# A change to a kernel

A Trainium2 kernel in raw Bass. Each change is traced through the code before it is run; then its result is given, and at the end why.

## The inputs

From the reference program:

~~~python
D_MODEL = 1024
BATCH = 1
SEQ = 256
DEPTH = 2
N_A_LAYERS = DEPTH // 2
N_B_LAYERS = DEPTH - N_A_LAYERS
MLSTM_HEADS = 4
MLSTM_INNER = 2 * D_MODEL
MLSTM_HEAD_DIM = MLSTM_INNER // MLSTM_HEADS
CONV_WIDTH = 4
MLSTM_CHUNK = 128
ATTN_HEADS = 16
ATTN_HEAD_DIM = D_MODEL // ATTN_HEADS
MOBA_BLOCK = 256
MOBA_TOPK = 3
MOBA_QCHUNK = 32
N_EXPERTS = 16
N_GROUPS = 4
EXPERTS_PER_GROUP = N_EXPERTS // N_GROUPS
MOE_TOPK = 2
D_FF_EXPERT = 512
MOE_ROW_BLOCK = 256
DEEPNORM_ALPHA = (2.0 * DEPTH) ** 0.25
DEEPNORM_BETA = (8.0 * DEPTH) ** -0.25
LN_EPS = 1e-5
N_MOD_PER_LAYER = 6
D_FF = 2816
FFN_RESID = 0.5
EPS = 1e-6
GM_WIDTH = 512
GM_GROUPS = 4
GM_GROUP_DIM = GM_WIDTH // GM_GROUPS
GM_CHUNK = 128
MLA_HEADS = 8
MLA_Q_RANK = 384
MLA_KV_RANK = 256
MLA_NOPE = 64
MLA_ROPE = 32
MLA_QK_DIM = MLA_NOPE + MLA_ROPE
MLA_V = 64
MLA_WIDTH = MLA_HEADS * MLA_V
ROPE_THETA = 10000.0
Q_BLOCK = 128
SSD_HEADS = 8
SSD_HEAD_DIM = 64
SSD_INNER = SSD_HEADS * SSD_HEAD_DIM
SSD_GROUPS = 2
def setup_inputs(seed=0):
    out = dict(first_inputs(seed))
    for name, value in second_inputs(seed + 1).items():
        if name != "x":
            out[name + "_2"] = value
    return out
def setup_inputs(seed=0):
    import zlib
    import numpy as np
    out = dict(_drawn_inputs(seed))
    spreads = {}
    factors = {'a_gn_g': 8.0,
     'a_skip': 8.0,
     'gm_v_norm_2': 7.39,
     'mla_q_norm_2': 8.0,
     'mla_kv_norm_2': 5.56,
     'mla_q_gain_2': 8.0,
     'mla_k_gain_2': 8.0,
     'ssd_conv_b_2': 3.019}
    for name, (base, spread) in spreads.items():
        noise = np.random.default_rng([zlib.crc32(name.encode()), seed]).standard_normal(out[name].shape)
        drawn = base * np.exp(spread * noise) if base else spread * noise
        out[name] = __import__('jax').numpy.asarray(drawn.astype(out[name].dtype))
    for name, factor in factors.items():
        out[name] = (out[name] * factor).astype(out[name].dtype)
    return out
~~~

## The kernel

This version passes the check below. Parts that the changes do not touch are left out, as marked.

~~~python
from contextlib import ExitStack
import numpy as np
import concourse.bass as bass
from concourse import mybir
F32 = mybir.dt.float32
F32R = mybir.dt.float32r
I32 = mybir.dt.int32
ALU = mybir.AluOpType
ACT = mybir.ActivationFunctionType
AX = mybir.AxisListType
P = 128
T = 256
TT = T // P
D = 1024
DC = D // P
DEPTH = 2
ALPHA = float(np.float32((2.0 * DEPTH) ** 0.25))
# ... lines 18 to 22 left out
DIC = DI // P
DH = DI // NH
DHC = DH // P
CONV = 4
PAD = CONV - 1
AH = 16
AD = D // AH
NE = 16
# ... lines 31 to 51 left out
O_XBC = O_Z + SI
O_DT = O_XBC + XBC
O_G = O_DT + SH
# ... lines 55 to 61 stand in the diff
HB = 128
SLOTS = 64
PAIRS = NE // 2
PAIR_UNITS = 6
PAIR_LOOP = (1, PAIRS // 2 - 1)
PAIR_STEPS = ("g", "u", "xg0", "xg1", "hT", "S", "d0", "d1")
LAST_STEPS = ("g", "u", "hT", "S", "d0", "d1")
BODY = 4
# ... lines 70 to 76 stand in the diff
    [("conv_w2", 64), ("conv_b2", 16)],
]
SOURCES = {"b_ada": "b_ada", "c": "c", "kvn": "mla_kv_norm_2", "ln_g": "ln_g", "ln_b": "ln_b", "conv_w": "a_conv_w",
# ... lines 80 to 82 left out
class Signal:
    def __init__(self, sem):
        self.sem, self.seen = sem, {}
    def upto(self, who, n=1):
        self.seen[who] = self.seen.get(who, 0) + n
        return self.seen[who]
def build(nc, A, out):
    ctx = ExitStack()
    with ctx:
        def sb(name, shape, dt=F32):
            return ctx.enter_context(nc.sbuf_tensor(name, shape, dt))
        def sem(name):
            return ctx.enter_context(nc.semaphore(name))
        wring = sb("wring", [P, WSLOTS, WCOLS])
        X = sb("X", [P, DC, T])
        H = sb("H", [P, DC, T])
        with nc.sbuf_tensor("H2", [P, DC, T], F32) as H2:
# ... lines 100 to 103 left out
        pcol = sb("pcol", [P, 4, P])
        ident = sb("ident", [P, P])
        ones = sb("ones", [P, P])
        upper = sb("upper", [P, TT, T])
        neg_st = sb("neg_st", [P, TT, T])
        neg_qk = sb("neg_qk", [P, TT, T])
        alibi = sb("alibi", [P, TT, T])
# ... lines 111 to 116 stand in the diff
        wr = sb("wr", [P, DC, NE])
        wif = sb("wif", [P, DIC, 2 * NH])
        bif = sb("bif", [NH, 2])
        brb = sb("brb", [P, NE])
        dtb = sb("dtb", [P, DEPTH, SH])
        alb = sb("alb", [P, DEPTH, SH])
        dsk = sb("dsk", [P, DEPTH, SI // P])
# ... lines 124 to 132 left out
        nrm = sb("nrm", [P, 2, T])
        sm = sb("sm", [P, 540])
        with nc.sbuf_tensor("arena", [P, 18904], F32) as arena:
# ... lines 136 to 151 left out
        bank = [ctx.enter_context(nc.psum_tensor(f"bank{i}", [P, 512], F32)) for i in range(4)]
# ... lines 153 to 163 left out
        col = {}
        for t, rows in enumerate(TABLE):
# ... lines 166 to 169 left out
        def vec(name, i):
            t, r = col[name]
            return pcol[:, t, r + i:r + i + 1]
        def mod(layer, s, which, k):
            i = ((layer * 2 + s) * 3 + which) * DC + k
            return mods[:, i:i + 1]
        def kvmod(which, k):
            i = DEPTH * 6 * DC + which * DC + k
            return mods[:, i:i + 1]
        w_landed = [sem(f"w_landed{i}") for i in range(WSLOTS)]
# ... lines 180 to 186 stand in the diff
        pool_steps = sem("pool_steps")
        act_steps = sem("act_steps")
# ... lines 189 to 191 left out
        h_ready = Signal(sem("h_ready"))
        h2_ready = Signal(sem("h2_ready"))
        x_ready = Signal(sem("x_ready"))
        sum_ready = Signal(sem("sum_ready"))
# ... lines 196 to 199 left out
        pad_cleared = Signal(sem("pad_cleared"))
# ... lines 201 to 215 left out
        h_hi_ready = Signal(sem("h_hi_ready"))
        h_lo_ready = Signal(sem("h_lo_ready"))
# ... lines 218 to 223 stand in the diff
        slots_ready = sem("slots_ready")
        gated_ready = sem("gated_ready")
        over_summed = sem("over_summed")
        flagged = sem("flagged")
        scattered = sem("scattered")
        over_landed, over_filled, over_moved, over_up, over_silu, over_scaled, over_hid, over_down = (
            [sem(f"over_{what}{l}") for l in range(DEPTH)]
            for what in ("landed", "filled", "moved", "up", "silu", "scaled", "hid", "down"))
        down_done = Signal(sem("down_done"))
# ... lines 233 to 259 left out
        def bank_of(name):
            return bank[uses[name] % 4]
        def full(name):
            k = uses[name]
            return bank_full[k % 4], k // 4 + 1
        def drained(name):
            k = uses[name]
            return bank_drained[k % 4], k // 4 + 1
# ... lines 268 to 292 left out
        def raw_tile(phase, q):
            _, tag, k, cols, m = split[phase][1][q]
# ... lines 295 to 298 left out
        first = 0
# ... lines 300 to 308 left out
        xin = view(512, TT, D)
        xm = view(0, DIC, PAD + T)
# ... lines 311 to 373 left out
        def _(pe):
            mm = nc.tensor.matmul
            def fill(name):
                k = len(uses)
                uses[name] = k
                if k >= 4:
                    pe.wait_ge(bank_drained[k % 4], k // 4)
                return bank[k % 4]
            def filled(name, ins):
                ins.then_inc(bank_full[uses[name] % 4], 1)
# ... lines 384 to 400 left out
            def part_product(phase, q, hi, lo, fresh=False):
                first, tiles = split[phase]
                name, _, n, _, _ = tiles[q]
                b = fill(name)
                for i, (w, x) in enumerate(((wt_hi, hi), (wt_lo, hi), (wt_hi, lo))):
                    if i < 2:
                        pe.wait_ge((wt_hi_ready, wt_lo_ready)[i], first + q + 1)
                    w = part_tile(w, phase, q)
                    for k in range(n):
                        if fresh and i != 1:
                            ready = x_lo_ready if i else x_hi_ready
                            pe.wait_ge(ready.sem, ready.upto("pe"))
                        last = mm(b[:, 0:T], w[:, k, :].bitcast(F32R), x[:, k, :].bitcast(F32R),
                                  start=(i + k == 0), stop=(i == 2 and k == n - 1))
                filled(name, last)
            def split_by(phase, q):
                freed[-1] = wt_lo_ready, split[phase][0] + q + 1
            def column_sums(name, src, n, fresh=None, moved=None):
                b = fill(name)
                for k in range(n):
                    if fresh is not None:
                        pe.wait_ge(fresh.sem, fresh.upto("pe"))
                    if moved is not None:
                        pe.wait_ge(*drained(f"{moved}{k}"))
# ... lines 425 to 443 stand in the diff
                for k in range(DC):
                    g = 32 * (k % 4)
                    last = mm(b[g:g + 32, :], cT[:, k, :], w[:, k, :], start=(k < 4), stop=(k >= DC - 4),
                              skip_group_check=True)
                filled(f"ada{n}", last)
                used_by(f"ada{n}")
            def ada_turn(n):
                pe.wait_ge(*drained(f"ada{n}"))
                b = fill(f"adaT{n}")
# ... lines 453 to 463 stand in the diff
                for m in range(4):
                    product(f"w_in{4 * n + m}", w[:, :, m * P:(m + 1) * P], H, h_ready if n + m == 0 else None)
                used_by(f"w_in{4 * n + 3}")
                for a in ADA_IN[n]:
                    ada_unit(a)
                    if a > ADA_FIRST:
                        ada_turn(a - 1)
            ada_turn(ADA_UNITS - 1)
# ... lines 472 to 554 left out
            def layer_norm(tag, y=None):
                column_sums(f"{tag}.mean", X, DC, None if y else sum_ready, y)
                column_sums(f"{tag}.var", SQ, DC, squared)
            def rms_norm(tag):
                column_sums(f"{tag}.ms", SQ, DC, squared)
            def swiglu(tag):
# ... lines 561 to 577 left out
                    last.then_inc(bank_full[k % 4], 1)
                def down(i, j, first=False, final=False):
                    for ready in (w_hi_ready, w_lo_ready):
# ... lines 581 to 586 stand in the diff
                                      skip_group_check=True)
                    last.then_inc(down_done.sem, 1)
                up(0, 0, True)
                turns, rest = divmod(STEPS - 1, BODY)
                for j in range(BODY):
                    up(0, j + 1)
                    down(0, j, first=(j == 0))
# ... lines 594 to 606 left out
            def routing(l):
                b = fill(f"logits{l}")
                for i in range(TT):
                    for k in range(DC):
                        if i == 0:
                            pe.wait_ge(h_ready.sem, h_ready.upto("pe"))
# ... lines 613 to 636 left out
            def moe(l):
                for n in range(2 * TT):
                    pe.wait_ge(*drained(f"ht{l}.{n}"))
                pe.wait_ge(slots_ready, PAIRS * l + 1)
# ... lines 641 to 656 left out
                def done(i, odd, step, ins):
# ... lines 658 to 664 left out
                def pair(i, odd):
                    first, last_pair = (isinstance(i, int) and 2 * i + odd == p for p in (0, PAIRS - 1))
                    for n in range(2):
                        pe.wait_ge(*(drained(names[n]) if first else pair_drained(l, i, odd - 1, f"xg{n}")))
# ... lines 669 to 671 left out
                    if not last_pair:
                        pe.wait_ge(slots_ready, i * 2 + (PAIRS * l + odd + 2))
# ... lines 674 to 679 left out
                    done(i, odd, "hT", last)
                    pe.wait_ge(gated_ready, i * 2 + (PAIRS * l + odd + 1))
                    b = take(i, odd, "S")
                    for j in range(TT):
                        last = nc.tensor.transpose(b[:, j * P:(j + 1) * P],
                                                   slot_g[:, j, :, :].rearrange("p e s -> p (e s)"), ident[:, :])
                    done(i, odd, "S", last)
                    w = [unit(i, odd, 4 + e, FE // P, D) for e in range(2)]
                    pe.wait_ge(*pair_drained(l, i, odd, "hT"))
                    for n in range(2):
                        done(i, odd, f"d{n}", halves(take(i, odd, f"d{n}"), hidT, FE // P, w, slice(n * 512, (n + 1) * 512)))
# ... lines 691 to 696 stand in the diff
                all_pairs(pe, pair)
                for p in range(PAIRS):
                    i, odd = divmod(p, 2)
                    for step in LAST_STEPS if p == PAIRS - 1 else PAIR_STEPS:
# ... lines 701 to 954 left out
            pe.wait_ge(x_ready.sem, DC * (1 + 2 * DEPTH))
# ... lines 956 to 964 left out
        def _(act):
            f = nc.scalar.activation
            def evac(name, dst, src=None, func=ACT.Copy, last=True, **kw):
                act.wait_ge(*full(name))
                ins = f(dst, bank_of(name)[0:dst.shape[0], 0:T] if src is None else src, func, **kw)
                if last:
                    ins.then_inc(drain_sem(name), 1)
            for t, rows in enumerate(TABLE):
# ... lines 973 to 981 stand in the diff
                act.dma_start(wr[:, :, :], A["moe_w_router"].rearrange("(k p) n -> p k n", p=P)).then_inc(small_landed, 16)
                act.dma_start(brb[:, :], A["moe_b_router"].partition_broadcast(P)).then_inc(small_landed, 16)
                act.dma_start(posi[:, :], A["positions_2"].rearrange("o (i p) -> p (o i)", p=P)).then_inc(small_landed, 16)
                act.dma_start(dtb[:, :, :], A["ssd_dt_bias_2"].partition_broadcast(P)).then_inc(small_landed, 16)
                act.dma_start(alb[:, :, :], A["ssd_a_log_2"].partition_broadcast(P)).then_inc(small_landed, 16)
                act.dma_start(gmw[:, :, :, :], A["gm_w_s_2"].rearrange("l g t s -> t l g s")).then_inc(small_landed, 16)
                act.dma_start(bsb[:, :, :, :], A["gm_b_s_2"].partition_broadcast(P)).then_inc(small_landed, 16)
                act.dma_start(gainb[:, 0, :, :], A["mla_q_gain_2"].partition_broadcast(P)).then_inc(small_landed, 16)
                act.dma_start(gainb[:, 1, :, :], A["mla_k_gain_2"].partition_broadcast(P)).then_inc(small_landed, 16)
                for l in range(DEPTH):
# ... lines 992 to 997 left out
            f(cT[:, :, :], pcol[:, t, r:r + DC].unsqueeze(2).broadcast_to([P, DC, 32]), ACT.Silu).then_inc(c_ready, 1)
# ... lines 999 to 1003 left out
            def conv_silu(m, dst, bias, n):
                act.wait_ge(conv_summed.sem, conv_summed.upto("act"))
                f(dst[:, m, :], dst[:, m, :], ACT.Silu, bias=vec(bias, n)).then_inc(conv_ready.sem, 1)
            act.wait_ge(pad_cleared.sem, pad_cleared.upto("act"))
# ... lines 1008 to 1021 left out
            def softplus_tail(e, u):
                act.wait_ge(abs_ready.sem, abs_ready.upto("act"))
                f(e, e, ACT.Exp, scale=-1.0).then_inc(aexp_ready.sem, 1)
# ... lines 1025 to 1027 left out
            for h in range(NH):
# ... lines 1029 to 1034 left out
                if h == 0:
                    act.wait_ge(rows_made.sem, rows_made.upto("act"))
                    f(lrow[6], lrow[6], ACT.Exp, scale=-1.0).then_inc(emt_ready.sem, 1)
# ... lines 1038 to 1048 left out
                f(W[:, 1, P:T], W[:, 1, P:T], ACT.Exp, bias=ucol[:, NH + h:NH + h + 1]).then_inc(wexp_ready.sem, 1)
# ... lines 1050 to 1052 left out
            def high(phase, q):
                first, tiles = split[phase]
# ... lines 1055 to 1058 left out
                if q >= WBUFS:
                    act.wait_ge(*full(tiles[q - WBUFS][0]))
                f(part_tile(wt_hi, phase, q).bitcast(F32R), raw_tile(phase, q), ACT.Copy).then_inc(wt_hi_ready, 1)
            def squares(fresh, moved=None):
                for k in range(DC):
                    if moved is None:
                        act.wait_ge(fresh.sem, fresh.upto("act"))
# ... lines 1066 to 1074 stand in the diff
            def routing(l):
                act.wait_ge(*drained(f"logits{l}"))
                f(sm[:, 32:64], sm[:, 32:64], ACT.Exp).then_inc(router_exp.sem, 1)
                for n in range(2 * TT):
                    i, half = divmod(n, 2)
                    evac(f"ht{l}.{n}", Htok[:, i, half * 512:(half + 1) * 512], bank_of(f"ht{l}.{n}")[:, :])
            def moe(l):
                for n in range(2):
                    evac(f"xg{l}.{n}", XG[:, 4 * n:4 * n + 4, :].rearrange("p k s -> p (k s)"), bank_of(f"xg{l}.{n}")[:, :])
                def move(i, odd, step, dst, func=ACT.Copy):
                    act.wait_ge(*pair_full(l, i, odd, step))
                    f(dst, pair_bank(l, i, odd, step)[:, :], func).then_inc(pair_drain_sem(l, i, odd, step), 1)
# ... lines 1087 to 1107 left out
            def swiglu(tag, n):
# ... lines 1109 to 1114 left out
                def step(i, j, ahead=2):
# ... lines 1116 to 1121 left out
                    if ahead >= 1:
                        if not (isinstance(i, int) and i == j == 0):
                            act.wait_ge(down_done.sem, i * BODY + (d0 + j))
                        high(i, j + 1, 2)
                high(0, 0, 0)
                for k in range(DC):
                    act.wait_ge(h_ffn_ready.sem, h_ffn_ready.upto("act"))
                    f(h_hi[:, k, :].bitcast(F32R), H[:, k, :], ACT.Copy).then_inc(h_hi_ready.sem, 1)
# ... lines 1130 to 1142 left out
            def attention(tag, heads, o):
                def exps(h):
                    act.wait_ge(score_ready.sem, score_ready.upto("act"))
                    S, E, c = Ss[h % 2], Es[h % 3], 64 + 8 * (h % 2)
                    f(E[:, 0, 0:P], S[:, 0, 0:P], ACT.Exp, bias=sm[:, c:c + 1], accum_out=sm[:, c + 2:c + 3])
                    f(E[:, 1, :], S[:, 1, :], ACT.Exp, bias=sm[:, c + 1:c + 2], accum_out=sm[:, c + 3:c + 4]) \
                        .then_inc(prob_exp.sem, 1)
                def turned(h):
                    name = f"{tag}.p{h}"
                    evac(name, PTs[h % 2][:, 0, :], last=False)
                    evac(name, PTs[h % 2][:, 1, P:T], bank_of(name)[:, T + P:2 * T])
                for it in range(heads + 3):
                    if it < heads:
                        exps(it)
                    if 2 <= it < heads + 2:
# ... lines 1158 to 1171 stand in the diff
                for i in range(TT):
                    evac(f"bv{n}.{i}", va[:, i, n * 512:(n + 1) * 512], bank_of(f"bv{n}.{i}")[:, :])
# ... lines 1174 to 1183 stand in the diff
                rms_norm(f"mx{l}")
                t = f"m{l}."
                for m in range(3):
# ... lines 1187 to 1191 left out
                for i in range(TT):
                    evac(f"{t}kr{i}", krs[:, i, :], bank_of(f"{t}kr{i}")[:, 0:ROPE])
                act.wait_ge(pad_cleared.sem, pad_cleared.upto("act"))
# ... lines 1195 to 1205 left out
                for n, src in enumerate((Qt, Kt)):
# ... lines 1207 to 1223 left out
                    f(qkb[n], qkb[n], ACT.Sqrt, scale=1.0 / QK, bias=eps_rms[:, :]).then_inc(qkstd_ready.sem, 1)
# ... lines 1225 to 1236 left out
                f(sm[:, 80:82], sm[:, 80:82], ACT.Sqrt, scale=1.0 / GMW, bias=eps_rms[:, :]).then_inc(vsq_ready.sem, 1)
# ... lines 1238 to 1247 left out
                for h in range(SH):
                    act.wait_ge(*full(f"{t}ss{h}"))
# ... lines 1250 to 1252 left out
                    f(x_hi[:, h, :].bitcast(F32R), H[:, h, :], ACT.Copy).then_inc(x_hi_ready.sem, 1)
# ... lines 1254 to 1262 left out
                for n in range(NB):
                    for m in range(DC):
# ... lines 1265 to 1267 left out
                        if m == 0:
# ... lines 1269 to 1275 left out
                            if n:
                                act.wait_ge(*full(f"{t}br{n - 1}.{DC - 1}"))
# ... lines 1278 to 1293 left out
        def _(dve):
            v = nc.vector
            tt, ts, stt = v.tensor_tensor, v.tensor_scalar, v.scalar_tensor_tensor
            steps = [0]
            def link(ins):
                ins.then_inc(dve_steps, 1)
                steps[0] += 1
                dve.wait_ge(dve_steps, steps[0])
            def moved(name, ins):
                ins.then_inc(drain_sem(name), 1)
            def rows(ap, n):
# ... lines 1305 to 1324 stand in the diff
                moved(f"adaT{n}", v.tensor_reduce(mods[:, 4 * n:4 * n + 4], src, AX.X, ALU.add))
            def finish_ada(n0, n1):
                for n in range(n0, n1):
                    dve.wait_ge(*drained(f"adaT{n}"))
# ... lines 1329 to 1344 stand in the diff
                link(ts(X[:, :, :], X[:, :, :], ALPHA, None, ALU.mult))
            modulate(H, 0, 0, h_ready)
            scale_residual()
            def conv(src, dst, m, taps):
                link(ts(dst[:, m, :], src[:, m, 0:T], taps[0], None, ALU.mult))
                for j in range(1, CONV):
                    ins = stt(dst[:, m, :], src[:, m, j:j + T], taps[j], dst[:, m, :], ALU.mult, ALU.add)
# ... lines 1352 to 1364 left out
            def log1p_exp(e, u, d, z):
# ... lines 1366 to 1368 left out
                ts(z, d, 0.0, None, ALU.is_equal).then_inc(plus_one.sem, 1)
# ... lines 1370 to 1379 left out
            stt(lrow[7], lrow[1], -1.0, lrow[1], ALU.mult, ALU.max).then_inc(abs_ready.sem, 1)
# ... lines 1381 to 1389 left out
            def mlstm_num(h):
                dve.wait_ge(*full(f"den{h}"))
# ... lines 1392 to 1397 left out
                for a in range(2):
                    name = f"num{h}.{a}"
                    dve.wait_ge(*full(name))
                    moved(name, tt(hm[:, 2 * a:2 * a + 2, :], bank_of(name)[:, :].rearrange("p (a t) -> p a t", a=2),
                                   rows(den_s, 2), ALU.mult))
                dve.wait_ge(*full(f"gmean{h}"))
                moved(f"gmean{h}", ts(nrm[:, 1, :], bank_of(f"gmean{h}")[:, 0:T], -1.0 / DH, None, ALU.mult))
                dve.wait_ge(*drained(f"gmean{h}"))
                tt(hm, hm, rows(nrm[:, 1, :], DHC), ALU.add).then_inc(hc_ready.sem, 1)
# ... lines 1407 to 1418 left out
            for h in range(NH):
                if h > 0:
                    mlstm_num(h - 1)
                for i in range(TT):
                    dve.wait_ge(*full(f"v{h}.{i}"))
# ... lines 1424 to 1426 left out
                dve.wait_ge(*full(f"mbc{h}"))
                b, W = bank_of(f"mbc{h}"), Wm[h % 2]
                tt(W[:, 0, :], b[:, 0:T], neg_st[:, 0, :], ALU.add)
                tt(W[:, 1, P:T], b[:, P:T], neg_st[:, 1, P:T], ALU.add).then_inc(dlog_ready.sem, 1)
                moved(f"mbc{h}", v.tensor_copy(den_s, b[:, T:2 * T]))
                dve.wait_ge(*full(f"mS{h}"))
                dve.wait_ge(wexp_ready.sem, wexp_ready.upto("dve"))
                b = bank_of(f"mS{h}")
                stt(Pm[h % 2][:, 0, :], b[:, 0:T], DH ** -0.5, W[:, 0, :], ALU.mult, ALU.mult)
# ... lines 1436 to 1448 stand in the diff
                moved(f"{tag}.mean", ts(nrm[:, 1, :], bank_of(f"{tag}.mean")[:, 0:T], -1.0 / D, None, ALU.mult))
                dve.wait_ge(*drained(f"{tag}.mean"))
                for m in range(DC):
# ... lines 1452 to 1468 stand in the diff
                for k in range(DC):
                    stt(H[:, k, :], X[:, k, :], vec(gain, l * DC + k), nrm[:, 0, :], ALU.mult, ALU.mult) \
                        .then_inc(ready.sem, 1)
                dve.wait_ge(ready.sem, ready.upto("dve", DC))
            def low(phase, q):
                first, tiles = split[phase]
                if q < len(tiles):
                    dve.wait_ge(wt_hi_ready, first + q + 1)
# ... lines 1477 to 1481 left out
            def routing(l):
# ... lines 1483 to 1486 left out
                dve.wait_ge(*full(f"logits{l}"))
# ... lines 1488 to 1521 left out
                dve.wait_ge(*full(f"rank{l}"))
# ... lines 1523 to 1531 left out
            def weigh_slots(l, i, odd):
                dve.wait_ge(slots_ready, i * 2 + (PAIRS * l + odd + 1))
                tt(slot_g, slot, by_slots(gate_t, i, odd), ALU.mult).then_inc(gated_ready, 1)
            def moe(l):
# ... lines 1536 to 1540 left out
                v.tensor_reduce(sm[:, 264:265], sm[:, 232:264], AX.X, ALU.add).then_inc(over_summed, 1)
                dve.wait_ge(*full(f"over{l}"))
                moved(f"over{l}", v.tensor_copy(sm[0:1, 265:266], bank_of(f"over{l}")[0:1, 0:1]))
                dve.wait_ge(*drained(f"over{l}"))
                ts(over_flag[0:1, l:l + 1], sm[0:1, 265:266], 0.5, None, ALU.is_gt).then_inc(flagged, 1)
                def pair(i, odd):
                    last_pair = isinstance(i, int) and 2 * i + odd == PAIRS - 1
                    if not last_pair:
                        first = isinstance(i, int) and 2 * i + odd == 0
                        dve.wait_ge(*(full(f"xg{l}.1") if first else pair_full(l, i, odd - 1, "xg1")))
                        dve.wait_ge(gated_ready, i * 2 + (PAIRS * l + odd + 1))
# ... lines 1552 to 1556 left out
                    v.tensor_copy(S_e, pair_bank(l, i, odd, "S")[:, 0:T]).then_inc(pair_drain_sem(l, i, odd, "S"), 1)
                    if not last_pair:
                        weigh_slots(l, i, odd + 1)
                    dve.wait_ge(*pair_full(l, i, odd, "d0"))
# ... lines 1561 to 1567 stand in the diff
                    blocks = FE // HB
                    dve.wait_ge(over_moved[l], NE // 2 + 1)
                    with dve.Fori(0, NE) as e:
# ... lines 1571 to 1577 left out
            def swiglu(tag, n):
# ... lines 1579 to 1601 left out
                for k in range(DC):
                    dve.wait_ge(h_hi_ready.sem, h_hi_ready.upto("dve"))
                    tt(h_lo[:, k, :].bitcast(F32R), H[:, k, :], h_hi[:, k, :], ALU.subtract).then_inc(h_lo_ready.sem, 1)
# ... lines 1605 to 1616 left out
            def attention(tag, heads, score):
# ... lines 1618 to 1620 left out
                def scores(h):
                    name, c, S = f"{tag}.s{h}", 64 + 8 * (h % 2), Ss[h % 2]
                    dve.wait_ge(*full(name))
# ... lines 1624 to 1628 left out
                    ts(sm[:, c:c + 2], sm[:, c + 4:c + 6], -1.0, None, ALU.mult).then_inc(score_ready.sem, 1)
                def normed(h):
# ... lines 1631 to 1634 left out
                    ts(E[:, 1, :], E[:, 1, :], sm[:, c + 7:c + 8], None, ALU.mult).then_inc(prob_ready.sem, 1)
# ... lines 1636 to 1640 left out
            def rotary_angles():
                two_pi = 2 * np.pi
                c1 = 6.28125
# ... lines 1644 to 1649 left out
                for i in range(TT):
                    last = ts(ang[:, i * HR:(i + 1) * HR], invf[:, :], posf[:, i:i + 1], None, ALU.mult)
                link(last)
                link(ts(cs, ang, 1.0 / two_pi, magic, ALU.mult, ALU.add))
                link(ts(cs, cs, magic, None, ALU.subtract))
                for c in (c1, c2, c3):
                    link(stt(ang, cs, -c, ang, ALU.mult, ALU.add))
                lim = 3.1415925
                link(ts(sn, ang, lim, -lim, ALU.min, ALU.max))
                link(ts(cs, ang, np.pi / 2, None, ALU.add))
# ... lines 1660 to 1681 stand in the diff
            done = [0]
# ... lines 1683 to 1690 stand in the diff
                half_step(f"f1{l}")
                rms_norm(f"mx{l}", "mix", l, h_ready)
                t = f"m{l}."
                v.memset(xb[:, :, 0:PAD], 0.0).then_inc(pad_cleared.sem, 1)
                dve.wait_ge(pad_cleared.sem, pad_cleared.upto("dve"))
                x8, a8, u8 = sm[:, 128:144], sm[:, 144:160], sm[:, 160:176]
                dtv, da = sm[:, 416:432].rearrange("p (i h) -> p i h", i=TT), sm[:, 432:448].rearrange("p (i h) -> p i h", i=TT)
                for name, src, n, gain, r in (("cq", cq, 3, "qn", 0), ("ckv", ckv, 2, "kvn", 1)):
                    dve.wait_ge(*drained(f"{t}{name}ms"))
                    link(v.reciprocal(nrm[:, r, :], nrm[:, r, :]))
# ... lines 1701 to 1707 left out
                dve.wait_ge(*full(f"{t}dt"))
# ... lines 1709 to 1712 left out
                stt(a8, x8, -1.0, x8, ALU.mult, ALU.max).then_inc(abs_ready.sem, 1)
# ... lines 1714 to 1718 left out
                for n, src in enumerate((Qt, Kt)):
                    ss = sm[:, 96 + 16 * n:112 + 16 * n]
                    if n:
                        dve.wait_ge(*full(f"{t}wT"))
# ... lines 1723 to 1725 left out
                    v.tensor_reduce(ss, qksq.rearrange("p (h d) -> p h d", d=QK), AX.X, ALU.add).then_inc(qkstd_ready.sem, 1)
# ... lines 1727 to 1751 left out
                for g in range(GMG):
                    dve.wait_ge(*full(f"{t}sp{g}"))
# ... lines 1754 to 1760 left out
                for i in range(TT):
                    dve.wait_ge(*full(f"{t}xs{i}"))
# ... lines 1763 to 1765 left out
                for g in range(SG):
                    dve.wait_ge(*full(f"{t}cb{g}"))
# ... lines 1768 to 1776 left out
                def output(c):
                    name = f"{t}y{2 * c}"
                    dve.wait_ge(*full(name))
# ... lines 1780 to 1804 left out
                for n in range(NB):
# ... lines 1806 to 1812 left out
                    for m in range(DC):
                        name, gate = f"{t}br{n}.{m}", sig[n % 2][:, m, :]
                        dve.wait_ge(*full(name))
# ... lines 1816 to 1829 left out
                for m in range(DC):
                    dve.wait_ge(*full(f"{t}o{m}"))
# ... lines 1832 to 1837 left out
        def _(sp):
# ... lines 1839 to 1963 left out
        def _(pool):
            g = nc.gpsimd
            n_steps = [0]
            def link(ins):
                ins.then_inc(pool_steps, 1)
                n_steps[0] += 1
                pool.wait_ge(pool_steps, n_steps[0])
# ... lines 1971 to 2017 left out
~~~

## The check

Each version is built for the chip and then run in the instruction-level simulator with its race detector on. The run must end, and the outputs must be finite and agree with the reference within bounds. A version can fail by a data race, a semaphore race, a deadlock, NaN or inf, wrong values, a read of memory that it has not written, or a refusal by the build. The simulator fills memory that was never written with NaN and refuses most reads of bytes that still belong to an earlier tile.

## Change 1, to the kernel above

~~~diff
--- before.py
+++ after.py
@@ -55,7 +55,7 @@
 NB = 3
 WSLOTS = 4
 WCOLS = DC * (512 + SH)
-ADA_FIRST = 6
+ADA_FIRST = 4
 ADA_UNITS = (DEPTH * 6 + 2) * D // 512
 ADA_IN = [[n for n in range(ADA_FIRST, ADA_UNITS) if (n - ADA_FIRST) * 8 // (ADA_UNITS - ADA_FIRST) == i]
           for i in range(8)]
@@ -70,7 +70,7 @@
 STEPS = FF // HB
 WBUFS = 3
 TABLE = [
-    [("b_ada", 112), ("c", 8), ("kvn", 4)],
+    [("c", 8), ("b_ada", 112), ("kvn", 4)],
     [("ln_g", 32), ("ln_b", 32), ("conv_w", 64)],
     [("conv_b", 16), ("gn_g", 16), ("skip", 16), ("ffn1", 16), ("mix", 16), ("ffn2", 16), ("gmv", 8), ("ssdn", 8),
      ("qn", 6)],
@@ -111,6 +111,7 @@
         slot_no = sb("slot_no", [P, SLOTS])
         over_flag = sb("over_flag", [1, DEPTH], I32)
         mods = sb("mods", [P, 112])
+        lnv = sb("lnv", [P, 6, DC])
         gmw = sb("gmw", [P, DEPTH, GMG, P])
         bsb = sb("bsb", [P, DEPTH, GMG, P])
         gainb = sb("gainb", [P, 2, DEPTH, QK])
@@ -180,7 +181,7 @@
         bank_full = [sem(f"bank_full{i}") for i in range(4)]
         bank_drained = [sem(f"bank_drained{i}") for i in range(4)]
         consts_made = sem("consts_made")
-        rows_landed = sem("rows_landed")
+        rows_landed = [sem(f"rows_landed{t}") for t in range(len(TABLE))]
         small_landed = sem("small_landed")
         x_landed = sem("x_landed")
         out_landed = sem("out_landed")
@@ -218,6 +219,9 @@
         w_hi_ready, w_lo_ready = ([sem(f"{name}_{part}_ready") for name in ("gate", "up", "down")]
                                   for part in ("hi", "lo"))
         hid_ready = sem("hid_ready")
+        sum_done = sem("sum_done")
+        part_scattered = sem("part_scattered")
+        normed = Signal(sem("normed"))
         wt_hi_ready, wt_lo_ready = sem("wt_hi_ready"), sem("wt_lo_ready")
         x_hi_ready, x_lo_ready = Signal(sem("x_hi_ready")), Signal(sem("x_lo_ready"))
         y_hi_ready, y_lo_ready = Signal(sem("y_hi_ready")), Signal(sem("y_lo_ready"))
@@ -425,19 +429,20 @@
                     last = mm(b[:, 0:T], ones[:, :], src[:, k, :], start=(k == 0), stop=(k == n - 1))
                 filled(name, last)
             pe.wait_ge(consts_made, N_CONST)
-            pe.wait_ge(rows_landed, 16 * sum(len(r) for r in TABLE))
-            for t, rows in enumerate(TABLE):
-                n = sum(m for _, m in rows)
+            def table(t):
+                pe.wait_ge(rows_landed[t], 16 * len(TABLE[t]))
+                n = sum(m for _, m in TABLE[t])
                 b = fill(f"table{t}")
                 filled(f"table{t}", nc.tensor.transpose(b[:, 0:n], prow[0:n, t, :], ident[0:n, 0:n]))
-            pe.wait_ge(x_landed, 16)
-            for kk in range(DC // 2):
-                b = fill(f"x{kk}")
-                for k in range(2 * kk, 2 * kk + 2):
-                    for i in range(TT):
-                        o = (k % 2) * T + i * P
-                        last = nc.tensor.transpose(b[:, o:o + P], xin[:, i, k * P:(k + 1) * P], ident[:, :])
-                filled(f"x{kk}", last)
+            def turn_x():
+                pe.wait_ge(x_landed, 16)
+                for kk in range(DC // 2):
+                    b = fill(f"x{kk}")
+                    for k in range(2 * kk, 2 * kk + 2):
+                        for i in range(TT):
+                            o = (k % 2) * T + i * P
+                            last = nc.tensor.transpose(b[:, o:o + P], xin[:, i, k * P:(k + 1) * P], ident[:, :])
+                    filled(f"x{kk}", last)
             def ada_unit(n):
                 w = weights(f"ada{n}")[:, 0:DC * 512].rearrange("p (k n) -> p k n", k=DC)
                 b = fill(f"ada{n}")
@@ -453,11 +458,16 @@
                 for m in range(4):
                     last = nc.tensor.transpose(b[:, m * P:(m + 1) * P], adar[n % 2][:, m * P:(m + 1) * P], ident[:, :])
                 filled(f"adaT{n}", last)
+            table(0)
             pe.wait_ge(c_ready, 1)
             for n in range(ADA_FIRST):
                 ada_unit(n)
                 if n > 0:
                     ada_turn(n - 1)
+                if n == 1:
+                    turn_x()
+                    for t in range(1, len(TABLE)):
+                        table(t)
             ada_turn(ADA_FIRST - 1)
             for n in range(2 * DI // 512):
                 w = weights(f"a_w_in{n}")[:, 0:DC * 512].rearrange("p (k n) -> p k n", k=DC)
@@ -581,6 +591,8 @@
                         pe.wait_ge(ready[2], i * BODY + (d0 + j + 1))
                     pe.wait_ge(hid_ready, i * BODY + (d0 + j + 1))
                     for m in range(DC):
+                        if final and m:
+                            last.then_inc(sum_done, 1)
                         for n, (w, x) in enumerate(((w_hi, hid_hi), (w_lo, hid_hi), (w_hi, hid_lo))):
                             last = mm(ysum(m), r(w[:, j % 2, 2, m * P:(m + 1) * P]), r(x[:, j % 2, :]),
                                       start=first and m % 2 == 0 and n == 0, stop=final and m % 2 == 1 and n == 2,
@@ -691,6 +703,8 @@
                     for step in ("S", "d0", "d1"):
                         pe.wait_ge(*pair_drained(l, i, odd, step))
                     for m in range(DC):
+                        if last_pair and m:
+                            last.then_inc(part_scattered, 1)
                         last = mm(ysum(m), ye[:, m * P:(m + 1) * P], S_e, start=first and m % 2 == 0,
                                   stop=last_pair and m % 2 == 1, skip_group_check=True)
                     last.then_inc(scattered, 1)
@@ -973,9 +987,10 @@
                 r = 0
                 for name, n in rows:
                     act.dma_start(prow[r:r + n, t, :], A[SOURCES[name]].flatten().rearrange("(r p) -> r p", p=P)) \
-                        .then_inc(rows_landed, 16)
+                        .then_inc(rows_landed[t], 16)
                     r += n
-            act.dma_start(xin, A["x"][0].rearrange("(i p) d -> p i d", p=P)).then_inc(x_landed, 16)
+                if t == 0:
+                    act.dma_start(xin, A["x"][0].rearrange("(i p) d -> p i d", p=P)).then_inc(x_landed, 16)
             with nc.allow_non_contiguous_dma(reason="small tables"):
                 act.dma_start(wif[:, :, :], A["a_w_if"][0].rearrange("(k p) n -> p k n", p=P)).then_inc(small_landed, 16)
                 act.dma_start(bif[:, :], A["a_b_if"].rearrange("o (g h) -> h (o g)", h=NH)).then_inc(small_landed, 16)
@@ -1066,9 +1081,14 @@
                     else:
                         act.wait_ge(*drained(f"{moved}{k}"))
                     f(SQ[:, k, :], X[:, k, :], ACT.Square).then_inc(squared.sem, 1)
-            def layer_norm(tag):
+            def layer_norm(tag, outs):
                 squares(centered)
                 evac(f"{tag}.var", nrm[:, 0, :], func=ACT.Sqrt, scale=1.0 / D, bias=eps_ln[:, :])
+                for n, (dst, ready) in enumerate(outs):
+                    for k in range(DC):
+                        act.wait_ge(normed.sem, normed.upto("act"))
+                        offset = lnv[:, 2 * n + 1, k:k + 1] if dst is not X else vec("ln_b", (2 * DEPTH - 1) * DC + k)
+                        f(dst[:, k, :], dst[:, k, :], ACT.Identity, bias=offset).then_inc(ready.sem, 1)
             def rms_norm(tag, moved=None):
                 squares(x_ready, moved)
                 evac(f"{tag}.ms", nrm[:, 0, :], func=ACT.Sqrt, scale=1.0 / D, bias=eps_rms[:, :])
@@ -1158,14 +1178,14 @@
                         turned(it - 2)
                     if it >= 4 and it % 2 == 0:
                         evac(f"{tag}.o{it - 4}", o[:, (it - 4) // 2, :])
-            layer_norm("ln00")
+            layer_norm("ln00", [(H, h_ready)])
             routing(0)
             moe(0)
             act.wait_ge(rope_in.sem, rope_in.upto("act"))
             for a in range(2):
                 last = f(trig[:, a, :, :], trig[:, a, :, :], ACT.Sin)
             last.then_inc(rope_ready.sem, 1)
-            layer_norm("ln01")
+            layer_norm("ln01", [(H2, h2_ready), (H, h_ready)])
             for m in range(DC):
                 evac(f"bk{m}", ka[:, m, :])
             for n in range(2):
@@ -1174,10 +1194,10 @@
             for m in range(DC):
                 evac(f"bq{m}", qa[:, m, :], scale=AD ** -0.5)
             attention("moba", AH, oa)
-            layer_norm("ln10")
+            layer_norm("ln10", [(H, h_ready)])
             routing(1)
             moe(1)
-            layer_norm("ln11")
+            layer_norm("ln11", [(X, x_ready)])
             for l in range(DEPTH):
                 rms_norm(f"f1{l}")
                 swiglu(f"f1{l}", 2 * l)
@@ -1305,20 +1325,11 @@
                 return ap.unsqueeze(1).broadcast_to([ap.shape[0], n, ap.shape[1]])
             def each(ap, n):
                 return ap.unsqueeze(2).broadcast_to([ap.shape[0], ap.shape[1], n])
-            for t, entries in enumerate(TABLE):
-                n = sum(m for _, m in entries)
+            def table(t):
+                n = sum(m for _, m in TABLE[t])
                 dve.wait_ge(*full(f"table{t}"))
                 moved(f"table{t}", v.tensor_copy(pcol[:, t, 0:n], bank_of(f"table{t}")[:, 0:n]))
-            for kk in range(DC // 2):
-                dve.wait_ge(*full(f"x{kk}"))
-                moved(f"x{kk}", v.tensor_copy(X[:, 2 * kk:2 * kk + 2, :],
-                                              bank_of(f"x{kk}")[:, :].rearrange("p (a t) -> p a t", a=2)))
-            for t in range(len(TABLE)):
-                dve.wait_ge(*drained(f"table{t}"))
-            for kk in range(DC // 2):
-                dve.wait_ge(*drained(f"x{kk}"))
-            v.memset(xm[:, :, 0:PAD], 0.0).then_inc(pad_cleared.sem, 1)
-            dve.wait_ge(pad_cleared.sem, pad_cleared.upto("dve"))
+            table(0)
             def ada(n):
                 dve.wait_ge(*full(f"adaT{n}"))
                 src = bank_of(f"adaT{n}")[:, :].rearrange("p (m g c) -> p m g c", m=4, g=4)[:, :, :, 0]
@@ -1329,16 +1340,30 @@
                 t, r = col["b_ada"]
                 c0, c1 = 4 * n0, 4 * n1
                 link(tt(mods[:, c0:c1], mods[:, c0:c1], pcol[:, t, r + c0:r + c1], ALU.add))
-                for g in range(c0, c1, 3 * DC):
-                    first, end = (g + DC, g + 3 * DC) if g < DEPTH * 6 * DC else (g + DC, g + 2 * DC)
-                    last = ts(mods[:, first:end], mods[:, first:end], 1.0, None, ALU.add)
+                for g in range(0, 4 * ADA_UNITS, 3 * DC):
+                    first, end = max(g + DC, c0), min(g + 3 * DC, c1)
+                    if first < end:
+                        last = ts(mods[:, first:end], mods[:, first:end], 1.0, None, ALU.add)
                 link(last)
             def modulate(dst, layer, s, ready):
                 for k in range(DC):
                     ts(dst[:, k, :], X[:, k, :], mod(layer, s, 1, k), mod(layer, s, 0, k), ALU.mult, ALU.add) \
                         .then_inc(ready.sem, 1)
             for n in range(ADA_FIRST):
+                if n == 1:
+                    for kk in range(DC // 2):
+                        dve.wait_ge(*full(f"x{kk}"))
+                        moved(f"x{kk}", v.tensor_copy(X[:, 2 * kk:2 * kk + 2, :],
+                                                      bank_of(f"x{kk}")[:, :].rearrange("p (a t) -> p a t", a=2)))
+                    for t in range(1, len(TABLE)):
+                        table(t)
                 ada(n)
+            for t in range(len(TABLE)):
+                dve.wait_ge(*drained(f"table{t}"))
+            for kk in range(DC // 2):
+                dve.wait_ge(*drained(f"x{kk}"))
+            v.memset(xm[:, :, 0:PAD], 0.0).then_inc(pad_cleared.sem, 1)
+            dve.wait_ge(pad_cleared.sem, pad_cleared.upto("dve"))
             finish_ada(0, ADA_FIRST)
             def scale_residual():
                 dve.wait_ge(h_ready.sem, h_ready.upto("dve", DC))
@@ -1436,13 +1461,28 @@
                 moved(f"mS{h}", stt(Pm[h % 2][:, 1, P:T], b[:, T + P:2 * T], DH ** -0.5, W[:, 1, P:T], ALU.mult, ALU.mult))
             mlstm_num(NH - 1)
             mlstm_out(NH - 1)
-            def layer_norm(tag, layer, s, y=None):
+            def layer_norm(tag, layer, s, y=None, outs=()):
+                t, r = col["ln_g"]
+                g = pcol[:, t, r + (layer * 2 + s) * DC:r + (layer * 2 + s + 1) * DC]
+                t, r = col["ln_b"]
+                b = pcol[:, t, r + (layer * 2 + s) * DC:r + (layer * 2 + s + 1) * DC]
+                for n, (_, shift, scale, _) in enumerate(outs):
+                    tt(lnv[:, 2 * n, :], g, mods[:, scale:scale + DC], ALU.mult)
+                    tt(lnv[:, 2 * n + 1, :], b, mods[:, scale:scale + DC], ALU.mult)
+                ts(lnv[:, 4, :], g, ALPHA, None, ALU.mult)
+                link(ts(lnv[:, 5, :], b, ALPHA, None, ALU.mult))
+                for n, (_, shift, scale, _) in enumerate(outs):
+                    link(tt(lnv[:, 2 * n + 1, :], lnv[:, 2 * n + 1, :], mods[:, shift:shift + DC], ALU.add))
                 for m in range(DC):
                     if y:
                         dve.wait_ge(*full(f"{y}{m}"))
                         moved(f"{y}{m}", stt(X[:, m, :], bank_of(f"{y}{m}")[:, 0:T], mod(layer, s, 2, m), X[:, m, :],
                                              ALU.mult, ALU.add))
                     else:
+                        if m < DC - 1:
+                            dve.wait_ge(part_scattered, layer * (DC - 1) + m + 1)
+                        else:
+                            dve.wait_ge(scattered, PAIRS * (layer + 1))
                         stt(X[:, m, :], ysum(m), mod(layer, s, 2, m), X[:, m, :], ALU.mult, ALU.add) \
                             .then_inc(sum_ready.sem, 1)
                 dve.wait_ge(*full(f"{tag}.mean"))
@@ -1452,17 +1492,25 @@
                     tt(X[:, m, :], X[:, m, :], nrm[:, 1, :], ALU.add).then_inc(centered.sem, 1)
                 dve.wait_ge(*drained(f"{tag}.var"))
                 link(v.reciprocal(nrm[:, 0, :], nrm[:, 0, :]))
+                if not outs:
+                    for m in range(DC):
+                        stt(X[:, m, :], X[:, m, :], g[:, m:m + 1], nrm[:, 0, :], ALU.mult, ALU.mult).then_inc(normed.sem, 1)
+                    normed.upto("dve", DC)
+                    return
+                for n, (dst, _, _, ready) in enumerate(outs):
+                    for m in range(DC):
+                        stt(dst[:, m, :], X[:, m, :], lnv[:, 2 * n, m:m + 1], nrm[:, 0, :], ALU.mult, ALU.mult) \
+                            .then_inc(normed.sem, 1)
+                    ready.upto("dve", DC)
+                dve.wait_ge(normed.sem, normed.upto("dve", DC * len(outs)))
                 for m in range(DC):
-                    last = tt(X[:, m, :], X[:, m, :], nrm[:, 0, :], ALU.mult)
+                    last = stt(X[:, m, :], X[:, m, :], lnv[:, 4, m:m + 1], nrm[:, 0, :], ALU.mult, ALU.mult)
                 link(last)
-                final = layer == DEPTH // 2 and s == 1
                 for m in range(DC):
-                    i = (layer * 2 + s) * DC + m
-                    last = ts(X[:, m, :], X[:, m, :], vec("ln_g", i), vec("ln_b", i), ALU.mult, ALU.add)
-                    if final:
-                        last.then_inc(x_ready.sem, 1)
-                if not final:
-                    link(last)
+                    last = ts(X[:, m, :], X[:, m, :], lnv[:, 5, m:m + 1], None, ALU.add)
+                link(last)
+            def modulation(layer, s):
+                return (layer * 2 + s) * 3 * DC, ((layer * 2 + s) * 3 + 1) * DC
             def rms_norm(tag, gain, l, ready):
                 dve.wait_ge(*drained(f"{tag}.ms"))
                 link(v.reciprocal(nrm[:, 0, :], nrm[:, 0, :]))
@@ -1561,7 +1609,6 @@
                     v.tensor_copy(ye[:, 0:512], pair_bank(l, i, odd, "d0")[:, :]) \
                         .then_inc(pair_drain_sem(l, i, odd, "d0"), 1)
                 all_pairs(dve, pair)
-                dve.wait_ge(scattered, PAIRS * (l + 1))
                 dve.wait_ge(flagged, l + 1)
                 flag = dve.value_load(over_flag[0:1, l:l + 1], min_val=0, max_val=1)
                 with dve.If(flag > 0):
@@ -1660,22 +1707,15 @@
                 link(ts(ang, cs, np.pi, None, ALU.is_gt))
                 link(stt(cs, ang, -two_pi, cs, ALU.mult, ALU.add))
                 ts(cs, cs, lim, -lim, ALU.min, ALU.max).then_inc(rope_in.sem, 1)
-            layer_norm("ln00", 0, 0, "y0.")
-            modulate(H, 0, 1, h_ready)
-            scale_residual()
+            layer_norm("ln00", 0, 0, "y0.", [(H, *modulation(0, 1), h_ready)])
             routing(0)
             rotary_angles()
             moe(0)
-            layer_norm("ln01", 0, 1)
-            for k in range(DC):
-                ts(H2[:, k, :], X[:, k, :], kvmod(1, k), kvmod(0, k), ALU.mult, ALU.add).then_inc(h2_ready.sem, 1)
-            modulate(H, 1, 0, h_ready)
-            scale_residual()
+            kv_shift = DEPTH * 6 * DC
+            layer_norm("ln01", 0, 1, None, [(H2, kv_shift, kv_shift + DC, h2_ready), (H, *modulation(1, 0), h_ready)])
             attention("moba", AH, lambda h, dst, b, i, n: stt(dst, alibi[:, i, 0:n], 2.0 ** (-8.0 * (h + 1) / AH), b,
                                                               ALU.mult, ALU.add))
-            layer_norm("ln10", 1, 0, "y1.")
-            modulate(H, 1, 1, h_ready)
-            scale_residual()
+            layer_norm("ln10", 1, 0, "y1.", [(H, *modulation(1, 1), h_ready)])
             routing(1)
             moe(1)
             layer_norm("ln11", 1, 1)
@@ -1683,8 +1723,11 @@
             def half_step(tag):
                 swiglu(tag, done[0] // STEPS)
                 done[0] += STEPS
-                dve.wait_ge(down_done.sem, done[0])
                 for m in range(DC):
+                    if m < DC - 1:
+                        dve.wait_ge(sum_done, (done[0] // STEPS - 1) * (DC - 1) + m + 1)
+                    else:
+                        dve.wait_ge(down_done.sem, done[0])
                     stt(X[:, m, :], ysum(m), 0.5, X[:, m, :], ALU.mult, ALU.add).then_inc(x_ready.sem, 1)
             for l in range(DEPTH):
                 rms_norm(f"f1{l}", "ffn1", l, h_ffn_ready)
~~~

### Trace

1. Hunks, in order.
 - `ADA_FIRST` goes 6 to 4, and `TABLE[0]` puts `c` first.
 - `lnv` [P, 6, 8] is added, 192 bytes per partition.
 - `rows_landed` becomes one semaphore per table. `sum_done`, `part_scattered` and `normed` are new.
 - PE: `table(t)` and `turn_x()` move between ada units.
 - PE `down` and `pair`: a per-m increment on the previous m's last matmul.
 - ACT: DMA order, and `layer_norm(tag, outs)` adds Identity passes.
 - DVE: table and x copies move, and `finish_ada` clips its ranges.
 - DVE `layer_norm` folds in modulation and ALPHA, and waits per m.
 - DVE `moe` loses `dve.wait_ge(scattered, PAIRS * (l + 1))`.
 - DVE `half_step` waits per m.

2. Constants. `ADA_UNITS` = 14*1024/512 = 28. Units 4..27 give 24*8/24, so three per `ADA_IN` entry, all covered. Four units fill mods 0..15: shift 0..7 and scale 8..15, which is what `modulate(H, 0, 0, h_ready)` reads. `finish_ada(0, 4)`: for g=0, first = max(8,0) = 8 and end = min(24,16) = 16. A later call from c0=16 gives 16..24 for g=0, so the gate gets its +1 once; the last g=96 gives 104..112. No column is added twice or lost. The later call itself is left out.

3. Startup banks. Use order on PE: table0=0, ada0=1, ada1=2, adaT0=3, x0..x3=4..7, table1..3=8..10, ada2=11, adaT1=12. x0 needs table0 drained; x3 needs adaT0 drained. DVE does `table(0)`, `ada(0)`, then at n=1 the x copies, tables 1..3 and `ada(1)`. That order matches PE, so no slot cycle exists in the printed lines. `rows_landed[0]` reaches 48 for three entries, matching `16 * len(TABLE[t])`. One semaphore per table means another table's DMA cannot fill the count.

4. Could `adar` overwrite `xin` now that ada units precede `turn_x`? `xin` lies at 512..2560 inside the range of `xm` (0..16*259 = 4144). Ada units also run beside the w_in products that fill `xm`, so overlap with that range would already clash there. The exact `adar` view is left out. The `xm` pad memset follows every `drained(x{kk})`, and each drain follows PE's completed read of `xin`.

5. `lnv`. Before use, DVE writes rows 2n and 2n+1 and rows 4 and 5, with `link(ts(lnv[:, 5, :], ...))` ahead of the add of shift. For ln00, shift is 24 and scale 32; for H2, 96 and 104. DVE's `dve.wait_ge(normed.sem, ...)` follows the dst writes; ACT reads `lnv[:, 2n+1]` only after `normed`. ACT's order n, k equals DVE's increment order. The next rewrite of `lnv` is behind PE products that waited for `h_ready`, whose results DVE waits for. Algebra: dst = xhat*(g*scale) + (b*scale + shift), X = ALPHA*(xhat*g + b): the old values up to rounding.

6. Is `h_ready` still consistent? ACT makes the increments in the layer norms, 8 per output; DVE keeps count with `ready.upto("dve", DC)`. For ln11, ACT raises `x_ready` eight times with ln_b index 24+k, which is (1*2+1)*8+k. PE's total of 40 still holds. DVE's next increments of `x_ready` come after ms sums that needed all eight. The removed `scale_residual` wait protected X against pending `modulate`; the reads of X that replace those are on DVE too, before the waited `normed`.

7. Per-m counts. In `pair`, `if last_pair and m: last.then_inc(part_scattered, 1)` fires at m=1..7 on the matmul of m-1: seven increments per layer. DVE waits `layer * (DC - 1) + m + 1`: 1..7, then 8..14, and m=7 waits `scattered`. In `down` it is likewise seven per half step, with DVE at `(done//STEPS - 1)*7 + m + 1`. The counts are right: the awaited matmul of m is complete.

8. Does a completed m suffice, though? `start=first and m % 2 == 0` and `stop=final and m % 2 == 1` pair m=0 with m=1: one start clears a whole 2 KiB bank, so `ysum(0)` and `ysum(1)` (256 fp32 each) must be halves of one bank. The definition of `ysum` is left out, but the single start for two m values would be meaningless otherwise.

9. Trip m=0 of `half_step`: `sum_done` reaches 1 when m=0's third product ends. DVE then runs `stt(X[:, 0, :], ysum(0), 0.5, ...)`, reading all 128 partitions of that bank. PE has no wait between m=0 and m=1, so its three matmuls write `ysum(1)` in that bank and those quadrants at the same time. The Trainium skill's PSUM page says a TensorE write and a VectorE read on one bank and quadrant collide even at disjoint columns, giving an error and bad reads. Before, `dve.wait_ge(down_done.sem, done[0])` put all eight m first; that wait now covers only m=7. Trip m=2 repeats against m=3; trip m=7 is clean.

10. The same happens earlier, in ln01. `part_scattered` 1 releases DVE on `ysum(0)` while PE starts `mm(ysum(1), ye[:, P:2 * P], S_e, ...)`. The removed `scattered` wait in `moe` had ordered this. The flag wait that remains concerns an earlier routing result and orders nothing against the final pair's scatter. DVE could be late and miss the overlap at m=0, but no semaphore enforces that.

11. Reading before the bank's stop: the hardware permits a synchronised read in mid-group, so that part does not give wrong sums. The bits are untouched by DVE, and m=1 has no start in the last pair.

12. Weighing: startup, `lnv`, ready counts and ada ranges close. The unordered DVE read against the PE write in one bank is met first in ln01, then in ln11 and at each half step. The bytes are disjoint, so a detector working only on bytes would let it through; one that works by bank should report it. The forecast is a PSUM bank conflict.

Verdict before the run: it fails with a data race (chance of passing: 36 in 100).

### Result

The version failed with a data race.

~~~text
PsumBankConflict: PSUM bank conflict (core 0): DVE READ(yacc0) and the earlier PE WRITE(yacc0) both use PSUM bank 4, partitions 0-31, and nothing orders them: the earlier instruction is PE instruction #1716 and engine DVE is only synchronized with PE instructions through #1715.
Prior Instruction I-2148 :  PE Matmult out=[dt.float32@yacc0_set+256:[[512, 128], [1, 256]]] in=[dt.float32@arena_set+6144:[[18904, 128], [1, 256]], dt.float32@arena_set+5248:[[18904, 128], [1, 128]]] start_tensor_calc=False stop_tensor_calc=True tile_size=(128, 128) tile_position=(0, 0)  update:S[part_scattered]++1
Current Instruction I-14297 : DVE TensorScalarPtr wait:S[part_scattered]>=1 out=[dt.float32@X_set:[[2048, 128], [1, 256]]] in=[dt.float32@yacc0_set:[[512, 128], [1, 256]], dt.float32@mods_set+40:[[112, 128], [1, 1]], dt.float32@X_set:[[2048, 128], [1, 256]]] op0=AluOpType.mult reverse0=False op1=AluOpType.add reverse1=False apply_transpose=False is_tensor_scalar_addr=False is_scalar_tensor_tensor=True is_tensor_tensor_scan=False negate_second_output=False  update:S[sum_ready]++1
~~~

## Trying a fix

Step 10 found this in ln01, and step 9 its twin in `half_step`: `part_scattered` >= 1 covers PE only through #1715, while #1716 writes `yacc0`+256, `ysum(1)`, in bank 4. Both waits must count the pair's odd m, and the last pair its whole product.

~~~diff
--- before.py
+++ after.py
@@ -1480,6 +1480,6 @@
                                              ALU.mult, ALU.add))
                     else:
-                        if m < DC - 1:
-                            dve.wait_ge(part_scattered, layer * (DC - 1) + m + 1)
+                        if m < DC - 2:
+                            dve.wait_ge(part_scattered, layer * (DC - 1) + (m | 1) + 1)
                         else:
                             dve.wait_ge(scattered, PAIRS * (layer + 1))
@@ -1725,6 +1725,6 @@
                 done[0] += STEPS
                 for m in range(DC):
-                    if m < DC - 1:
-                        dve.wait_ge(sum_done, (done[0] // STEPS - 1) * (DC - 1) + m + 1)
+                    if m < DC - 2:
+                        dve.wait_ge(sum_done, (done[0] // STEPS - 1) * (DC - 1) + (m | 1) + 1)
                     else:
                         dve.wait_ge(down_done.sem, done[0])
~~~

Within each round of seven increments the waits become 2, 2, 4, 4, 6, 6, and m = 6 and 7 wait for `scattered` or `down_done`. Every read then follows both halves of its bank, while PE may still write later banks. No increment changes, so no count is unreachable. The remaining risk is a fault after ln01 that the first stop hid: the `normed` handoff to ACT, the aliasing of `H2`, or `x_ready` after ln11. Chance of passing: 82 in 100.

The patched version passed the check.

The run confirms that no bank conflict is left in ln01 or the half steps and that nothing behind the first stop fails; the patched version was not run on a chip. The patch cures the fault. It gives up the overlap of the even m's read with the odd m's product and keeps the overlap between banks; m = 6 shares its bank with m = 7, the last one, so its wait is the one for the whole product. No run tested the `sum_done` hunk alone.

## Why change 1 failed

The deciding rule is that two engines may not use one bank and quadrant unordered, even on different bytes; the message applies it and the PSUM page of the Trainium skill states it. Before the change, the whole-result waits on `scattered` and `down_done` stood ahead of the first read. A run on the chip would be harmed when the accesses overlap: the page reports an error status and wrong reads. That overlap is not run.

The trace in hindsight. The forecast before the first run was right. Steps 8 to 10 decided it and hold. The message confirms the bank pairing that step 8 inferred without the left-out `ysum`, and answers step 12's doubt: between two engines in PSUM this detector works by bank and quadrant. Steps 2, 3 and 4 leaned partly on left-out lines (the later `finish_ada` call, some drains, the `adar` view); the patched version keeps those parts unchanged and passes the simulator. The half-step conflict of step 9 was never reached in the failing version; the patched version removes it. The risks that the try named (`normed`, `H2`, `x_ready`) did not show.

To carry over. When one wait for a whole PSUM result is split into waits per piece, check that every PE write to the bank and quadrant the reader touches, not just to its own columns, is ordered either before the read or after it.
